# A change to a kernel

A Trainium2 kernel in raw Bass. Each change is traced through the code before it is run; then its result is given, and at the end why.

## The inputs

From the reference program:

~~~python
D_MODEL = 1024
BATCH = 1
SEQ = 256
DEPTH = 2
CTX_LEN = 256
GRID_W = 64
EPS = 1e-6
MLSTM_HEADS = 4
MLSTM_HEAD_DIM = D_MODEL // 8
MLSTM_WIDTH = MLSTM_HEADS * MLSTM_HEAD_DIM
MLSTM_CHUNK = 128
FORGET_BIAS = 4.0
SGU_GROUPS = 4
SGU_WIDTH = D_MODEL // 4
SGU_CHUNK = 128
CONV_WIDTH = D_MODEL // 4
CONV_K = 31
MIX_WIDTH = MLSTM_WIDTH + SGU_WIDTH + CONV_WIDTH
FFN_HIDDEN = int(math.ceil(8 * D_MODEL / 3 / 256)) * 256
Q_OFF = 0
K_OFF = MLSTM_WIDTH
V_OFF = 2 * MLSTM_WIDTH
O_OFF = 3 * MLSTM_WIDTH
GATE_OFF = 4 * MLSTM_WIDTH
SGU_OFF = GATE_OFF + 4 * MLSTM_HEADS
CONV_OFF = SGU_OFF + 2 * SGU_WIDTH
IN_COLS = CONV_OFF + 2 * CONV_WIDTH
HEAD_DIM = 64
N_HEADS = D_MODEL // HEAD_DIM
HEADS_A = N_HEADS // 2
HEADS_B = N_HEADS - HEADS_A
GQA_GROUP = 4
KV_A = HEADS_A // GQA_GROUP
KV_B = HEADS_B // GQA_GROUP
WINDOW = 128
Q_BLOCK = 128
HEADS_C = D_MODEL // (2 * HEAD_DIM)
FFN_HIDDEN_2 = ((8 * D_MODEL // 3 + 255) // 256) * 256
ROPE_THETA = 10000.0
NEG_INF = -1e30
def setup_inputs(seed=0):
    out = dict(first_inputs(seed))
    for name, value in second_inputs(seed + 1).items():
        if name != "x":
            out[name + "_2"] = value
    return out
def setup_inputs(seed=0):
    import zlib
    import numpy as np
    out = dict(_drawn_inputs(seed))
    spreads = {}
    factors = {'norm1_g': 5.265,
     'mlstm_g': 8.0,
     'sgu_ln_g': 8.0,
     'sgu_ln_b': 8.0,
     'sgu_b': 8.0,
     'conv_b': 8.0,
     'conv_ln_g': 8.0,
     'conv_ln_b': 8.0,
     'norm2_g': 6.511,
     'final_g': 2.76,
     'norm_mix_w_2': 8.0,
     'norm_ffn_w_2': 6.717,
     'ev_qn_a_2': 8.0,
     'ev_kn_a_2': 8.0,
     'ev_qn_b_2': 8.0,
     'ev_kn_b_2': 8.0,
     'ev_sink_a_2': 8.0,
     'od_qn_2': 8.0,
     'od_kn_2': 8.0,
     'od_lq1_2': 64.0,
     'od_lk1_2': 64.0,
     'od_lq2_2': 4.819,
     'od_lk2_2': 53.261,
     'od_subln_2': 64.0}
    for name, (base, spread) in spreads.items():
        noise = np.random.default_rng([zlib.crc32(name.encode()), seed]).standard_normal(out[name].shape)
        drawn = base * np.exp(spread * noise) if base else spread * noise
        out[name] = __import__('jax').numpy.asarray(drawn.astype(out[name].dtype))
    for name, factor in factors.items():
        out[name] = (out[name] * factor).astype(out[name].dtype)
    return out
~~~

## The kernel

This version passes the check below. Parts that the changes do not touch are left out, as marked.

~~~python
import math
import numpy as np
import concourse.bass as bass
from concourse import mybir
from concourse.alu_op_type import AluOpType as ALU
F32 = mybir.dt.float32
F32R = mybir.dt.float32r
ACT = mybir.ActivationFunctionType
AX = mybir.AxisListType
P = 128
D = 1024
KD = D // P
SEQ = 256
TOK = 2 * SEQ
TC = TOK // P
X, C = slice(0, SEQ), slice(SEQ, TOK)
EPS = 1e-6
GRID_W = 64
# ... lines 19 to 28 left out
SLOTS = 4
HUGE = 3.0e38
B_MOD, N1, N2 = 0, 48, 56
B_QKVO, B_SC, M_G, SL_G, SL_B, C_B, CL_G, CL_B, B_GATE = 64, 80, 88, 92, 94, 96, 98, 100, 102
QN_A, KN_A, QN_B, KN_B, SUB = 64, 65, 66, 67, 68
FINAL_G = 32
G_TAB, CW_TAB, L_TAB = 0, 1, (2, 3, 4, 5)
Q_T, K_T, V_T, O_T, U_T, SV_T, CA_T, CG_T = 0, 4, 8, 12, 16, 18, 20, 22
N_OUT = (TOK, SEQ, TOK, SEQ)
# ... lines 38 to 46 stand in the diff
        for part, count in parts:
            self.begin[part] = n
            self.begin[part, "end"] = n = n + count
    def at(self, part, i):
        return self.sem, self.begin[part] + i + 1
    def end(self, part):
        return self.sem, self.begin[part, "end"]
class Item:
    def __init__(self, w, row0, k, col0, c):
        self.src = w[row0:row0 + k * P, col0:col0 + c].rearrange("(k p) c -> p k c", p=P)
        self.k, self.c, self.tiles = k, c, c // P
class Plan:
# ... lines 59 to 64 stand in the diff
        A = self.A
        self.item, self.proj, self.outp, self.gu, self.down = [], {}, {}, {}, {}
        def add(*a):
            self.item.append(Item(*a))
            return len(self.item) - 1
        for L in range(4):
# ... lines 71 to 86 left out
        for it in self.item:
# ... lines 88 to 93 stand in the diff
            return nc.alloc_sbuf_tensor(name, list(shape), F32)
        self.ident, self.mean_d, self.mean_c = sb("ident", P, P), sb("mean_over_d", P, P), sb("mean_over_256", P, P)
        self.halves, self.swap = sb("mean_over_head_halves", P, P), sb("rope_swap", P, P)
        self.cos, self.sin = sb("cos", P, SEQ), sb("sin", P, SEQ)
        self.blocked, self.window = sb("blocked", P, 2, P), sb("window", P, 2, P)
        self.eps = sb("eps", P, 1)
        self.zrow, self.orow = sb("zeros_row", 64, P), sb("ones_row", 64, P)
        self.xT = sb("xT", P, KD, TOK)
        self.ring = sb("weight_slots", P, SLOTS, SLOT)
        self.w_high = nc.alloc_sbuf_tensor("weights_high", [P, 2, SLOT], F32R)
        self.w_low = nc.alloc_sbuf_tensor("weights_low", [P, 2, SLOT], F32R)
# ... lines 105 to 111 stand in the diff
        self.sgu_bb = sb("sgu_bias_rows", P, 2, 2, P)
# ... lines 113 to 120 stand in the diff
        self.SCR = SCR = 2048 + 2 * KD * TOK
        sb("arena", P, 24 * TOK + SCR + KD * TOK + 16)
        y_at = region + (24 * TOK + SCR) * 4
        scr_at = region + 24 * TOK * 4
        at = nc.alloc_sbuf_tensor_at
        self.yT = at("yT", [P, KD, TOK], F32, offset=y_at)
# ... lines 127 to 131 left out
        self.scr = at("scratch", [P, SCR], F32, offset=scr_at)
# ... lines 133 to 139 stand in the diff
        self.prod = self.scr[:, 2 * TOK:4 * TOK].rearrange("p (b n) -> p b n", b=2)
        self.gate_w = self.big[:, Q_T:Q_T + 2, :].rearrange("p a (b c) -> p (a b) c", c=P)
        yT, big = self.yT, self.big
# ... lines 143 to 160 left out
    def cut(self, at, *shapes):
        out = []
        for dims in shapes:
# ... lines 164 to 169 left out
            out.append(a)
            at += n
# ... lines 172 to 177 stand in the diff
    def signals(self):
        nc = self.nc
# ... lines 180 to 198 stand in the diff
        assert {p for p, _ in sums} == set(order)
        self.first_squared = S("first_squares_made", (0, 8))
        self.squared = S("squares_made", *((p, 8) for p in order if p != "first"))
        self.square_added = S("squares_added", *((p, 8) for p in order))
# ... lines 203 to 250 left out
        self.att_prod, self.att_out = S("attention_products", *((L, units[L]) for L in att)), S("attention_out", *((L, units[L]) for L in att))
# ... lines 252 to 269 stand in the diff
        pool.wait_ge(*m.gates_done.end(L))
        pool.memset(m.v_x[:, :, :, HD:W1], 1.0).then_inc(m.ones_set.sem, 1)
def tensor_program(m, pe):
    bank, ident, xT, yT, big = m.bank, m.ident, m.xT, m.yT, m.big
    h_high, h_low = m.h_high, m.h_low
    def mm(o, w, r, start, stop, shared=False):
        return pe.matmul(o, w, r, start=start, stop=stop, skip_group_check=shared)
    def mm3(o, w, x, start, stop):
        mm(o, w[0], x[0], start, False)
        mm(o, w[0], x[1], False, False)
        return mm(o, w[1], x[0], False, stop)
    def turn(o, a):
# ... lines 282 to 295 stand in the diff
        else:
# ... lines 297 to 305 stand in the diff
        c = slice(t * P, (t + 1) * P)
        if e >= 4:
            pe.wait_ge(*m.projected.at(L, e - 4))
# ... lines 309 to 322 stand in the diff
            projected_tile(L, e, n, lambda k: m.norm_low.at(("mix", L), 2 * k + 1))
# ... lines 324 to 337 left out
        for part in range(2):
# ... lines 339 to 393 left out
    def mlstm(L):
# ... lines 395 to 445 left out
        for e in range(10):
            if e < 8:
                weights_of(e, *units[e])
            if 1 <= e <= 8:
# ... lines 450 to 455 stand in the diff
                i = turn(bank[j][:, c * P:(c + 1) * P], m.H[:, c, j * HD:(j + 1) * HD])
            i.then_inc(m.post_turned.sem, 1)
    def mixer_out(L):
        n = N_OUT[L]
        per = n // SEQ
        for e in range(KD):
# ... lines 462 to 472 left out
# ... lines 473 to 487 stand in the diff
                    if p == 6:
                        pe.wait_ge(*m.added.at(("down", L, 0), per * (6 + 2 * t) - 1))
                    elif f >= 2:
                        pe.wait_ge(*(m.prod_made if side else m.silu_made).at(L, f - 2))
                    for k in range(KD):
                        if t == 0 and k in (0, KD // 2):
                            weights(g, k // (KD // 2))
                        if f == 0 and side == 0:
# ... lines 496 to 503 stand in the diff
        for f in range(KD):
# ... lines 505 to 516 left out
# ... lines 517 to 527 stand in the diff
# ... lines 528 to 531 left out
    def norm_rope(L, tiles, sq):
        def summed(e):
# ... lines 534 to 538 left out
        def rotated(e):
# ... lines 540 to 542 left out
            mm(bank[2 + e % 2][:, X], m.swap[:, :], big[:, tiles[e][0], X], True, True).then_inc(m.swapped.sem, 1)
        for e in range(len(tiles) + 2):
            if e < len(tiles):
# ... lines 546 to 551 stand in the diff
        def scores(e):
# ... lines 553 to 555 left out
            for a, (q, kk) in enumerate(u["maps"]):
# ... lines 557 to 561 left out
                if u["mask"] is not None:
                    at, which = u["mask"]
# ... lines 564 to 614 left out
    def odd_mixer(L):
# ... lines 616 to 626 left out
# ... lines 627 to 638 stand in the diff
        mlstm(L)
        mixer_out(L)
        if L == 1:
# ... lines 642 to 656 stand in the diff
# ... lines 657 to 675 left out
def vector_program(m, dve):
    bank, xT, yT, big, cols, rs = m.bank, m.xT, m.yT, m.big, m.cols, m.rs
    tt, ts, stt, column = dve.tensor_tensor, dve.tensor_scalar, dve.scalar_tensor_tensor, m.column
    def muladd(o, a, s, b, op0=ALU.mult, op1=ALU.add):
        return stt(out=o, in0=a, scalar=s, in1=b, op0=op0, op1=op1)
    def low_weights(g):
        it = m.item[g]
        w = it.k * it.c
        for q in range(2):
            c = slice(q * w // 2, (q + 1) * w // 2)
            dve.wait_ge(*m.high_made.at(0, 2 * g + q))
            tt(m.w_low[:, g % 2, c], m.ring[:, g % SLOTS, c], m.w_high[:, g % 2, c].bitcast(F32), ALU.subtract).then_inc(m.low_made.sem, 1)
# ... lines 688 to 727 stand in the diff
        if also:
            dve.wait_ge(*m.root.at(also, 1))
        dve.wait_ge(*m.gains.at(L, 2 * which + 1))
# ... lines 731 to 772 left out
        part = t[32 * d:32 * d + 32]
# ... lines 774 to 830 left out
    def conv_taps(L):
# ... lines 832 to 834 left out
        rows = SEQ // GRID_W
# ... lines 836 to 844 left out
        out, n, before = [], 2, [1] * len(chains_)
# ... lines 846 to 860 left out
    def conv_steps(L, taps, turn):
        for o, i_, t, before, at in taps:
            if at == turn:
                dve.wait_ge(*m.conv.at(L, before))
                muladd(o, i_, t, o).then_inc(m.conv.sem, 1)
# ... lines 866 to 878 stand in the diff
                elif e == 2:
                    gate_weights(L)
            else:
# ... lines 882 to 896 left out
                elif s in (13, 15):
# ... lines 898 to 905 stand in the diff
            layer_norm(L, 1, part, n)
    def mlstm(L):
# ... lines 908 to 970 left out
        for e in range(10):
            if e < 8:
                weights_of(e, *units[e])
            if 1 <= e <= 8:
# ... lines 975 to 980 stand in the diff
        tt(m.post_sq[:, 0:N, :], Hv, Hv, ALU.mult).then_inc(m.post_v.sem, 1)
        dve.wait_ge(*m.post_v.at(L, 0))
        dve.tensor_reduce(m.post_ms[:, 0:N], m.post_sq[:, 0:N, :], AX.X, ALU.add).then_inc(m.post_v.sem, 1)
# ... lines 984 to 988 left out
    def cut_y(L):
        n = N_OUT[L]
        for k in range(KD):
            dve.wait_ge(*m.y_high.at(L, k))
            tt(m.h_low[:, k, 0:n], yT[:, k, 0:n], m.h_high[:, k, 0:n].bitcast(F32), ALU.subtract).then_inc(m.y_low.sem, 1)
    def add_gated(part, f, b, L, gate, n):
        for v in range(n // SEQ):
            t = slice(v * SEQ, (v + 1) * SEQ)
# ... lines 997 to 1010 stand in the diff
            next_weights(gate)
# ... lines 1012 to 1020 stand in the diff
                dve.wait_ge(*m.tile_done.at(0, m.item[up].first_tile + t))
# ... lines 1022 to 1043 stand in the diff
        dve.tensor_copy(o, bank[b][:, :].rearrange("p (c q) -> p c q", c=TC)).then_inc(m.v_tokens.sem, 1)
    def norm_rope(L, tiles, gain_of, r_, t1):
# ... lines 1046 to 1050 left out
        def rotated(e):
# ... lines 1052 to 1056 left out
            tt(xx, xx, t1[:, e % 2, :], ALU.add).then_inc(m.rotated.sem, 1)
        for e in range(len(tiles) + 2):
            if 1 <= e <= len(tiles):
# ... lines 1060 to 1065 stand in the diff
        def scores(e):
# ... lines 1067 to 1158 left out
    def odd_mixer(L):
# ... lines 1160 to 1167 left out
        for k in range(KD):
# ... lines 1169 to 1171 left out
                dve.wait_ge(*m.sub_v.end(L))
# ... lines 1173 to 1210 stand in the diff
    def ln_exp_tables():
        act.preload_act_table_set("natural_log_exp_and_others")
    def high_weights(g):
        it = m.item[g]
        w = it.k * it.c
        act.wait_ge(m.slot_filled[g % SLOTS], 16 * (g // SLOTS + 1))
        if g >= 2:
            act.wait_ge(*m.tile_done.at(0, m.item[g - 2].last_tile))
        for q in range(2):
            c = slice(q * w // 2, (q + 1) * w // 2)
            F(m.w_high[:, g % 2, c], m.ring[:, g % SLOTS, c], ACT.Copy).then_inc(m.high_made.sem, 1)
# ... lines 1222 to 1235 stand in the diff
        F(yT[:, 2 + k % 4, t], xT[:, k, t], ACT.Square).then_inc(m.squared.sem, 1)
    def rstd(place, t, b=7):
        ln_exp_tables()
        act.wait_ge(*m.square_added.end(place))
        F(rs[:, t], bank[b][:, t], ACT.Ln, bias=m.eps[:, :]).then_inc(m.root.sem, 1)
        act.wait_ge(*m.root.at(place, 0))
# ... lines 1242 to 1257 stand in the diff
        act.wait_ge(*m.gates_done.end(L))
        F(g_, bank[7][0:64, :], ACT.Identity, bias=bias[0:64, :]).then_inc(m.gate_act.sem, 1)
        F(m.lf, bank[7][64:P, :], ACT.Identity, bias=bias[64:P, :]).then_inc(m.gate_act.sem, 1)
# ... lines 1261 to 1263 left out
        F(a, a, ACT.Exp, scale=-1.0).then_inc(m.gate_act.sem, 1)
        act.wait_ge(*m.gate_act.at(L, 3))
        F(a, a, ACT.Ln, bias=m.orow[:, 0:1]).then_inc(m.gate_act.sem, 1)
# ... lines 1267 to 1280 left out
    def layer_norm(L, which, part, n):
# ... lines 1282 to 1294 left out
        else:
            bias = column(L_TAB[L], (SL_B, CL_B)[which], 2)
# ... lines 1297 to 1307 left out
    def mlstm_projection(L):
        n, tab = N_OUT[L], L_TAB[L]
        normed(0, L, TOK)
# ... lines 1311 to 1322 stand in the diff
                projected_tile(L, e, f, big[:, tile, 0:n], n, bias=column(tab, B_SC + e))
# ... lines 1324 to 1330 left out
            else:
# ... lines 1332 to 1340 left out
                elif 9 <= s <= 11:
# ... lines 1342 to 1349 stand in the diff
        n = N_OUT[L]
# ... lines 1351 to 1354 left out
        for e in range(10):
# ... lines 1356 to 1359 left out
            if 1 <= e <= 8:
# ... lines 1361 to 1363 left out
                    act.wait_ge(*m.normal.at(L, (3 * ((e - 3) // 2), 3 * ((e - 3) // 2) + 1)[(e - 3) % 2]))
# ... lines 1365 to 1370 stand in the diff
        ms = m.post_ms[:, 0:nch * HEADS]
        act.wait_ge(*m.post_v.at(L, 1))
        F(ms, ms, ACT.Ln, bias=m.eps[:, :], scale=1.0 / HD).then_inc(m.post_s.sem, 1)
        act.wait_ge(*m.post_s.at(L, 4))
        F(ms, ms, ACT.Exp, scale=-0.5).then_inc(m.post_s.sem, 1)
# ... lines 1376 to 1380 left out
    def mixer_out(L):
        n = N_OUT[L]
        for e in range(KD):
            if e % 2 == 0:
# ... lines 1385 to 1392 stand in the diff
            next_weights(gate)
            for t in range(2):
                f = 2 * p + t
                local = f if p < 6 else f - 12
                if t == 1:
                    next_weights(up)
                act.wait_ge(*m.tile_done.at(0, m.item[gate].first_tile + t))
                if f >= 2:
                    act.wait_ge(*m.prod_made.at(L, f - 2))
# ... lines 1402 to 1425 stand in the diff
        down(L, 1, lambda f: square(("ffn", L), f, slice(0, n)))
        if L == 1:
            rstd("context", C, 6)
        rstd(("ffn", L), slice(0, n))
    def norm_rope(L, tiles, sq, r_, finished=None):
# ... lines 1431 to 1445 left out
        for e in range(len(tiles) + 2):
            if e < len(tiles):
                squares(e)
            if 1 <= e <= len(tiles):
# ... lines 1450 to 1455 stand in the diff
# ... lines 1456 to 1480 left out
    def even_mixer(L):
        normed(0, L, TOK)
        for e in range(12):
# ... lines 1484 to 1489 stand in the diff
                for h in range(2):
                    for half in range(2):
                        F(m.kd[64 * half:64 * half + 64, tile // 10, h, :], big[64 * h:64 * h + 64, tile, :],
                          ACT.Copy).then_inc(m.keys_spread.sem, 1)
# ... lines 1494 to 1498 left out
    def odd_mixer(L):
# ... lines 1500 to 1509 left out
        for k in range(KD):
# ... lines 1511 to 1527 stand in the diff
        cut_y(L)
        mixer_out(L)
        if L == 1:
# ... lines 1531 to 1547 stand in the diff
# ... lines 1548 to 1552 left out
def shape_constants():
# ... lines 1554 to 1557 left out
    swap = np.zeros((P, P), f)
# ... lines 1559 to 1580 left out
    rows = np.zeros((6, P, P), f)
# ... lines 1582 to 1584 left out
    for at, a in ((0, i["c"]), (8, i["c_ctx"]), (16, i["c_2"]), (24, i["c_ctx_2"]), (FINAL_G, i["final_g"])):
# ... lines 1586 to 1589 left out
        for at, a in ((B_MOD, i["b_mod"]), (N1, i["norm1_g"]), (N2, i["norm2_g"]), (M_G, i["mlstm_g"]), (SL_G, i["sgu_ln_g"]),
                      (SL_B, i["sgu_ln_b"]), (C_B, i["conv_b"]), (CL_G, i["conv_ln_g"]), (CL_B, i["conv_ln_b"])):
# ... lines 1592 to 1597 left out
        for at, a in ((B_MOD, i["mod_b_2"]), (N1, i["norm_mix_w_2"]), (N2, i["norm_ffn_w_2"])):
            put(t, at, a[l])
    for t, at, a in ((4, QN_A, "ev_qn_a_2"), (4, KN_A, "ev_kn_a_2"), (4, QN_B, "ev_qn_b_2"), (4, KN_B, "ev_kn_b_2"),
                     (5, QN_A, "od_qn_2"), (5, KN_A, "od_kn_2")):
# ... lines 1602 to 1604 left out
    halves = np.repeat(i["sgu_b"].reshape(2, 2, 2, P), 64, axis=2)
# ... lines 1606 to 1623 left out
    A = {n: nc.dram_tensor(n, a.shape, mybir.dt.from_np(a.dtype), kind="ExternalInput").ap() for n, a in arrays.items()}
# ... lines 1625 to 1629 left out
~~~

## The check

Each version is built for the chip and then run in the instruction-level simulator with its race detector on. The run must end, and the outputs must be finite and agree with the reference within bounds. A version can fail by a data race, a semaphore race, a deadlock, NaN or inf, wrong values, a read of memory that it has not written, or a refusal by the build. The simulator fills memory that was never written with NaN and refuses most reads of bytes that still belong to an earlier tile.

## Change 1, to the kernel above

~~~diff
--- before.py
+++ after.py
@@ -38,9 +38,8 @@
 N_TILES = (24, 24, 12, 24)
 STEPS = ((2, 3, 0, 1), (3, 2, 1, 0))
 G_, W_, E_, KW_ = (0, 0), (0, 64), (1, 0), (1, 64)
-MOD_PAIRS = 24
-CHAIN = 2 * KD
-EARLY = 8
+THIRD = 2048
+SIDES = 2
 class Signal:
     def __init__(self, nc, name, parts):
         self.sem, self.begin, n = nc.alloc_semaphore(name), {}, 0
@@ -59,6 +58,7 @@
     def __init__(self, nc, A, out):
         self.nc, self.A, self.out = nc, A, out
         self.items()
+        self.schedule()
         self.memory()
         self.signals()
     def items(self):
@@ -88,6 +88,32 @@
             it.first_tile = n
             n += it.tiles
             it.last_tile = n - 1
+    def schedule(self):
+        self.mod_steps, self.mod_turn, self.mod_end = {}, {}, {}
+        self.load_before = {}
+        places = [(("start", k), -1) for k in range(KD)]
+        places += [(("proj", 0, e), self.proj[0][e // 2]) for e in range(24) if e % 3 < 2]
+        for L, down0, down1 in ((0, range(0, 8, 2), range(6)), (2, (0, 4), ())):
+            if L == 2:
+                places += [(("mlstm", 1, e), self.proj[1][-1]) for e in range(1, 9)]
+                places += [(("proj", 2, e), self.proj[2][e // 2]) for e in range(1, 12, 2)]
+                places += [(("rope", 2, e), self.proj[2][-1]) for e in (0, 4)]
+            places += [(("hidden", L, f), self.gu[L, f // 2][1]) for f in range(12)]
+            places += [(("down", L, 0, f), self.down[L, 0][f]) for f in down0]
+            places += [(("hidden", L, f), self.gu[L, f // 2][1]) for f in range(12, 22)]
+            places += [(("down", L, 1, f), self.down[L, 1][f]) for f in down1]
+        assert len(places) == 4 * 3 * KD
+        for s, (place, g) in enumerate(places):
+            self.mod_steps.setdefault(place, []).append(s)
+            if s + SIDES < len(places) and s + SIDES >= KD:
+                before = g + 6 if g >= 0 else SLOTS
+                self.load_before.setdefault(before, []).append(s + SIDES)
+            if s % KD == KD - 1:
+                self.mod_end[place] = s // KD
+        turns = [("proj", 0, 11), ("proj", 0, 23), ("hidden", 0, 8), ("down", 0, 0, 7), ("hidden", 0, 20), ("down", 0, 1, 6),
+                 ("mlstm", 1, 9), ("rope", 2, 8), ("hidden", 2, 8), ("hidden", 2, 13), ("down", 2, 1, 0)]
+        for third, place in enumerate(turns):
+            self.mod_turn[place] = third + 1
     def memory(self):
         nc = self.nc
         def sb(name, *shape):
@@ -105,7 +131,7 @@
         self.cols = sb("parameter_columns", P, 6, P)
         self.mods = sb("modulation", P, 4, 2, 48)
         self.coef = sb("norm_gains", P, 2, 2, KD)
-        self.cvec = sb("condition_vectors", P, 2, KD, 2)
+        self.cvec = sb("condition_vectors", P, KD, 32)
         self.sgu_wT = sb("sgu_wT", P, 2, 4, P)
         self.gate_raw = sb("gate_weights_raw", P, 2, KD, 16)
         self.evac_scale = sb("projection_scales", P, 16)
@@ -113,8 +139,7 @@
         self.sinks, self.nsinks = sb("sinks", P, 8), sb("minus_sinks", P, 8)
         self.lams = sb("lambda", P, 8)
         self.rs = sb("rstd", P, TOK)
-        self.side = sb("modulation_slots", P, 2, KD, 256)
-        self.ones = sb("ones", P, 1)
+        self.side = sb("modulation_slots", P, SIDES, THIRD)
         self.decay = sb("state_decay", P, 2, TC, HEADS)
         self.carried_m, self.minus_end_m = sb("carried_maximum", 64, 5), sb("minus_maximum_at_end", 64, 4)
         region = nc.sbuf_base + (-nc.sbuf_base) % 64
@@ -133,7 +158,6 @@
         self.h_high = at("input_high", [P, KD, TOK], F32R, offset=scr_at + 2048 * 4)
         self.h_low = at("input_low", [P, KD, TOK], F32R, offset=scr_at + (2048 + KD * TOK) * 4)
         self.bank = [nc.alloc_psum_tensor(f"bank{b}", [P, 512], F32) for b in range(8)]
-        self.acc = [self.rs[:, X], self.rs[:, C]]
         self.lamv = self.big[:, 0, 0:5 * HEAD_DIM].rearrange("p (n q) -> p n q", n=5)
         self.t_ = self.yT[:, 0:2, :]
         self.silu = self.scr[:, 0:2 * TOK].rearrange("p (b n) -> p b n", b=2)
@@ -172,6 +196,10 @@
         return out
     def column(self, table, at, n=1):
         return self.cols[:, table, at:at + n]
+    def mod_bank(self, third):
+        return self.bank[(4, 5, 4, 5, 4, 5, 4, 4, 4, 5, 4, 5)[third]]
+    def mod_rows(self, third):
+        return self.scr[:, 0:TOK] if third == 0 else self.rs[:, :]
     def parts(self, g):
         it = self.item[g]
         return [w[:, g % 2, 0:it.k * it.c].rearrange("p (k c) -> p k c", k=it.k) for w in (self.w_high, self.w_low)]
@@ -180,19 +208,19 @@
         def S(name, *parts):
             return Signal(nc, name, parts)
         layers = range(4)
-        self.columns_in, self.input_in = S("columns_loaded", (0, 16)), S("input_loaded", (0, 32))
-        self.tables_in, self.context_in = S("tables_loaded", (0, 12 * 16)), S("next_context_loaded", (0, 16))
+        self.columns_in, self.input_in = S("columns_loaded", (0, 32)), S("input_loaded", (0, 32))
+        self.tables_in, self.context_in = S("tables_loaded", (0, 11 * 16)), S("next_context_loaded", (0, 16))
         self.slot_filled = [nc.alloc_semaphore(f"weight_slot_filled{s}") for s in range(SLOTS)]
-        self.side_filled = [nc.alloc_semaphore(f"modulation_slot_filled{s}") for s in range(2)]
+        self.side_filled = [nc.alloc_semaphore(f"modulation_slot_filled{s}") for s in range(SIDES)]
         self.stored = nc.alloc_semaphore("stored")
         self.high_made, self.low_made = S("weight_halves_high", (0, 2 * len(self.item))), S("weight_halves_low", (0, 2 * len(self.item)))
         self.tile_done = S("weight_tile_multiplied", (0, self.item[-1].last_tile + 1))
         self.consts, self.conditions = S("constants_set", (0, 8)), S("conditions_activated", (0, 4))
         self.params_v, self.lam_exp = S("parameters_derived", (0, 9)), S("lambda_exponents", (0, 2))
-        self.chain, self.summed = S("modulation_chain_steps", *((l, CHAIN * MOD_PAIRS) for l in layers)), S(
-            "modulation_pairs_summed", *((l, MOD_PAIRS) for l in layers))
-        self.biased, self.gains = S("modulation_pairs_biased", *((l, MOD_PAIRS) for l in layers)), S(
-            "norm_gains_made", *((l, 4) for l in layers))
+        self.stepped, self.mod_out, self.mod_turned = S("modulation_steps_multiplied", (0, 96)), S("modulation_rows_out", (0, 12)), S(
+            "modulation_turned", (0, 12))
+        self.biased, self.gains = S("modulation_thirds_biased", *((l, 3) for l in layers)), S(
+            "norm_gains_made", (0, 4), (1, 4), (2, 4), (3, 4))
         sums = [("first", 8), *[x for L in layers for x in (
             (("out", L), 8), *(() if L == 3 else ((("ffn", L), 8),)), *(((("context", 8), ("final", 8))) if L == 1 else ()))]]
         order = ["first", ("out", 0), ("ffn", 0), ("out", 1), "context", ("ffn", 1), "final", ("out", 2), ("ffn", 2), ("out", 3)]
@@ -252,18 +280,28 @@
         self.sub_v, self.sub_s = S("sub_norm_steps", (3, 10)), S("sub_norm_root", (3, 1))
         self.o_turned, self.o_scaled = S("attention_out_turned", (2, 8), (3, 8)), S("attention_out_scaled", (3, 8))
 def sync_program(m, sp):
-    for t, src in ((m.xT[:, :, X], "p_x"), (m.xT[:, :, C], "p_ctx")):
-        sp.dma_start(t, m.A[src]).then_inc(m.input_in.sem, 16)
-    for dst, name in ((m.sgu_wT, "p_sgu_wT"), (m.gate_raw, "p_gate_weights"), (m.sgu_bb, "p_sgu_bias_rows"), (m.sinks, "p_sinks"),
-                      (m.ident, "k_ident"), (m.halves, "k_halves"), (m.swap, "k_swap"), (m.cos, "k_cos"), (m.sin, "k_sin"),
-                      (m.blocked, "k_blocked"), (m.window, "k_window")):
-        sp.dma_start(dst[tuple([slice(None)] * len(dst.shape))], m.A[name]).then_inc(m.tables_in.sem, 16)
-    sp.dma_start(m.lamv[:, 0:4, :], m.A["p_lambda_vectors"]).then_inc(m.tables_in.sem, 16)
-    for g, it in enumerate(m.item):
+    def step(s):
+        third, k = divmod(s, KD)
+        w = (m.A["w_mod"], m.A["mod_w_2"])[third // 6][third // 3 % 2]
+        if s >= SIDES:
+            sp.wait_ge(*m.stepped.at(0, s - SIDES))
+        at = THIRD * (third % 3)
+        sp.dma_start(m.side[:, s % SIDES, :], w[k * P:(k + 1) * P, at:at + THIRD]).then_inc(m.side_filled[s % SIDES], 16)
+    def weights(g):
+        it = m.item[g]
         if g >= SLOTS:
             sp.wait_ge(*m.low_made.at(0, 2 * (g - SLOTS) + 1))
         s = g % SLOTS
         sp.dma_start(m.ring[:, s, 0:it.k * it.c].rearrange("p (k c) -> p k c", k=it.k), it.src).then_inc(m.slot_filled[s], 16)
+    for s in range(SIDES):
+        step(s)
+    weights(0)
+    for s in range(SIDES, KD):
+        step(s)
+    for g in range(1, len(m.item)):
+        for s in m.load_before.get(g, ()):
+            step(s)
+        weights(g)
 def pool_program(m, pool):
     for L in range(2):
         pool.wait_ge(*m.tile_done.at(0, m.item[m.proj[L][-1]].last_tile))
@@ -282,14 +320,28 @@
         return pe.transpose(o, a, ident[0:a.shape[0], 0:a.shape[0]])
     def weights(g, half):
         pe.wait_ge(*m.low_made.at(0, 2 * g + half))
-    def sums(l4, q):
-        pe.wait_ge(*m.chain.at(l4, CHAIN * (q + 1) - 1))
-        if q >= 2:
-            pe.wait_ge(*m.biased.at(l4, q - 2))
-        for t in range(2):
-            for v in range(2):
-                i = mm(bank[4 + q % 2][:, 2 * t + v:2 * t + v + 1], m.acc[v][:, t * P:(t + 1) * P], m.ones[:, :], True, True)
-        i.then_inc(m.summed.sem, 1)
+    def mod_step(s):
+        third, k = divmod(s, KD)
+        pe.wait_ge(m.side_filled[s % SIDES], 16 * (s // SIDES + 1))
+        if k == 0:
+            pe.wait_ge(*m.conditions.at(0, 3 if third >= 6 else 1))
+            if third >= 2:
+                pe.wait_ge(*m.biased.at(0, third - (1 if third in (7, 8) else 2)))
+        for j in range(4):
+            i = mm(m.mod_bank(third)[32 * j:32 * j + 32, :], m.cvec[:, k, :], m.side[:, s % SIDES, 512 * j:512 * j + 512], k == 0, k == KD - 1)
+        i.then_inc(m.stepped.sem, 1)
+    def mod_turn(third):
+        picked = ident[:, :].rearrange("p (j r) -> p j r", j=4)[:, :, 0:2]
+        rows = m.mod_rows(third)
+        pe.wait_ge(*m.mod_out.at(0, third))
+        for c in range(4):
+            i = mm(m.mod_bank(third)[:, 8 * c:8 * c + 8].rearrange("p (j v) -> p j v", j=4), rows[:, c * P:(c + 1) * P], picked, True, True)
+        i.then_inc(m.mod_turned.sem, 1)
+    def modulate(*place):
+        if place in m.mod_turn:
+            mod_turn(m.mod_turn[place])
+        for s in m.mod_steps.get(place, ()):
+            mod_step(s)
     def add_square(place, k, t, b=7):
         if place == "first":
             pe.wait_ge(*m.first_squared.at(0, k))
@@ -297,9 +349,6 @@
             pe.wait_ge(*m.squared.at(place, k))
         slot = (m.slot_of[place] + k) % 4
         mm(bank[b][:, t], m.mean_d[:, :], yT[:, 2 + slot, t], k == 0, k == KD - 1).then_inc(m.square_added.sem, 1)
-    def modulation_step(s):
-        if s % 3 == 2:
-            sums(0, EARLY + s // 3)
     def projected_tile(L, e, n, ready):
         g, t = m.proj[L][e // 2], e % 2
         hi, lo = m.parts(g)
@@ -309,14 +358,11 @@
         for k in range(KD):
             if t == 0 and k in (0, KD // 2):
                 weights(g, k // (KD // 2))
-            if L == 0 and k == KD // 2 and 2 * e < 3 * (MOD_PAIRS - EARLY):
-                modulation_step(2 * e)
             if e == 0:
                 pe.wait_ge(*ready(k))
             i = mm3(bank[e % 4][:, 0:n], (hi[:, k, c], lo[:, k, c]), (h_high[:, k, 0:n], h_low[:, k, 0:n]), k == 0, k == KD - 1)
         i.then_inc(m.tile_done.sem, 1)
-        if L == 0 and 2 * e + 1 < 3 * (MOD_PAIRS - EARLY):
-            modulation_step(2 * e + 1)
+        modulate("proj", L, e)
     def mlstm_projection(L):
         n = N_OUT[L]
         for e in range(8):
@@ -450,6 +496,7 @@
                 states_of(e - 1, *units[e - 1])
             if 2 <= e:
                 output_of(e - 2, *units[e - 2])
+            modulate("mlstm", L, e)
         pe.wait_ge(*m.post_v.end(L))
         for j in range(HEADS):
             for c in range(nch):
@@ -473,15 +520,15 @@
             i.then_inc(m.tile_done.sem, 1)
             if e:
                 add_square(("out", L), e - 1, slice(0, n))
+            modulate("out", L, e)
         add_square(("out", L), KD - 1, slice(0, n))
-    def hidden(L, pairs, l4):
+    def hidden(L, pairs):
         n = N_OUT[L]
         per = n // SEQ
         for p in pairs:
             gate, up = m.gu[L, p]
             for t in range(2):
                 f, c = 2 * p + t, slice(t * P, (t + 1) * P)
-                qs = () if l4 is None else (20 + 2 * t, 21 + 2 * t) if p == 10 else (f,)
                 for side, g in enumerate((gate, up)):
                     hi, lo = m.parts(g)
                     b = bank[2 * t + side]
@@ -496,8 +543,7 @@
                             pe.wait_ge(*m.norm_low.at(("ffn", L), per * (k + 1) - 1))
                         i = mm3(b[:, 0:n], (hi[:, k, c], lo[:, k, c]), (h_high[:, k, 0:n], h_low[:, k, 0:n]), k == 0, k == KD - 1)
                     i.then_inc(m.tile_done.sem, 1)
-                    for q in qs[:-1] if side == 0 else qs[-1:]:
-                        sums(l4, q)
+                modulate("hidden", L, f)
     def down(L, part, place):
         n, nk, tile0 = N_OUT[L], (12, 10)[part], 12 * part
         per = n // SEQ
@@ -517,11 +563,12 @@
             i.then_inc(m.tile_done.sem, 1)
             if place and f:
                 add_square(place, f - 1, slice(0, n))
-    def feed_forward(L, l4):
+            modulate("down", L, part, f)
+    def feed_forward(L):
         n = N_OUT[L]
-        hidden(L, range(6), l4)
+        hidden(L, range(6))
         down(L, 0, None)
-        hidden(L, range(6, 11), l4)
+        hidden(L, range(6, 11))
         down(L, 1, ("ffn", L) if L < 3 else None)
         if L < 3:
             add_square(("ffn", L), KD - 1, slice(0, n))
@@ -546,6 +593,7 @@
                 summed(e)
             if 2 <= e:
                 rotated(e - 2)
+            modulate("rope", L, e)
     def attend(L, units, Pb, PT, width):
         s_banks, t_banks, o_banks = (0, 1, 2, 7), (3, 4), (5, 6)
         maps = len(units[0]["maps"])
@@ -627,12 +675,13 @@
         pe.wait_ge(*m.sub_v.end(L))
         from_tokens(L, m.od_o, 2)
     pe.wait_ge(*m.consts.end(0))
-    for q in range(EARLY):
-        if q == 4:
-            pe.wait_ge(*m.input_in.end(0))
-            for k in range(KD):
-                add_square("first", k, slice(0, TOK))
-        sums(0, q)
+    for k in range(KD):
+        mod_step(k)
+        if 2 <= k < 6:
+            for q in range(2):
+                add_square("first", 2 * (k - 2) + q, slice(0, TOK))
+    pe.wait_ge(*m.columns_in.end(0))
+    mod_turn(0)
     pe.wait_ge(*m.tables_in.end(0))
     for L in range(2):
         mlstm_projection(L)
@@ -642,15 +691,15 @@
             pe.wait_ge(*m.context_in.end(0))
             for k in range(KD):
                 add_square("context", k, C, 6)
-        feed_forward(L, (1, 2)[L])
+        feed_forward(L)
     for k in range(KD):
         add_square("final", k, X, 5)
     even_mixer(2)
     mixer_out(2)
-    feed_forward(2, 3)
+    feed_forward(2)
     odd_mixer(3)
     mixer_out(3)
-    feed_forward(3, None)
+    feed_forward(3)
 def even_tiles(m):
     return [(t, TOK) for t in (4, 0, 1, 2, 3, 10, 6, 7, 8, 9)]
 def odd_tiles(m):
@@ -688,40 +737,21 @@
     def next_weights(g):
         if g + 1 < len(m.item):
             low_weights(g + 1)
-    def chains(l4, q):
-        blk, p = l4 // 2, l4 * MOD_PAIRS + q
-        dve.wait_ge(m.side_filled[p % 2], 16 * (p // 2 + 1))
-        if p:
-            dve.wait_ge(*m.summed.at(0, p - 1))
-        w = m.side[:, p % 2, :, :]
-        for k in range(KD):
-            for v in range(2):
-                c = m.cvec[:, blk, k, v:v + 1]
-                if k:
-                    dve.wait_ge(*m.chain.at(0, CHAIN * p + 2 * (k - 1) + v))
-                    i = muladd(m.acc[v], w[:, k, :], c, m.acc[v])
-                else:
-                    i = ts(m.acc[v], w[:, k, :], c, None, ALU.mult)
-                i.then_inc(m.chain.sem, 1)
-    def bias(l4, q):
-        dve.wait_ge(*m.summed.at(l4, q))
-        o = m.mods[:, l4, :, 2 * q:2 * q + 2].rearrange("p v t -> p t v")
-        b = cols[:, L_TAB[l4], B_MOD + 2 * q:B_MOD + 2 * q + 2].unsqueeze(2).to_broadcast([P, 2, 2])
-        tt(o, bank[4 + q % 2][:, 0:4].rearrange("p (t v) -> p t v", t=2), b, ALU.add).then_inc(m.biased.sem, 1)
+    def bias(third):
+        l4, at = third // 3, 16 * (third % 3)
+        dve.wait_ge(*m.mod_turned.at(0, third))
+        o = m.mods[:, l4, :, at:at + 16].rearrange("p v (j c) -> p c j v", j=4)
+        b = cols[:, L_TAB[l4], B_MOD + at:B_MOD + at + 16].rearrange("p (j c) -> p c j", j=4).unsqueeze(3).to_broadcast([P, 4, 4, 2])
+        tt(o, m.mod_bank(third)[:, 0:32].rearrange("p (c j v) -> p c j v", c=4, j=4), b, ALU.add).then_inc(m.biased.sem, 1)
+    def modulate(*place):
+        if place in m.mod_turn:
+            bias(m.mod_turn[place])
     def gains(l4, which):
         at, s = ((N1, 8), (N2, 32))[which]
-        dve.wait_ge(*m.biased.at(l4, EARLY - 1 if which == 0 else MOD_PAIRS - 1))
+        dve.wait_ge(*m.biased.at(l4, 2 * which))
         for v in range(2):
             muladd(m.coef[:, which, v, :], m.mods[:, l4, v, s:s + KD], 1.0, column(L_TAB[l4], at, KD), ALU.add,
                    ALU.mult).then_inc(m.gains.sem, 1)
-    def modulation_step(s):
-        q = EARLY + s // 3
-        if s % 3 == 0:
-            chains(0, q)
-        elif s % 3 == 2:
-            bias(0, q)
-            if q == MOD_PAIRS - 1:
-                gains(0, 1)
     def normed(which, L, n, place, also=None):
         part, per = (("mix", "ffn")[which], L), n // SEQ
         dve.wait_ge(*m.root.at(place, 1))
@@ -866,13 +896,10 @@
     def mlstm_projection(L):
         n = N_OUT[L]
         normed(0, L, TOK, "first" if L == 0 else ("ffn", 0))
-        early = 3 * (MOD_PAIRS - EARLY) if L == 0 else 0
         taps = conv_taps(L)
         for e in range(24):
             if e % 2 == 0:
                 next_weights(m.proj[L][e // 2])
-            if 2 * e < early:
-                modulation_step(2 * e)
             if e < 8:
                 if e == 1 and L == 0:
                     rest_of_parameters()
@@ -898,8 +925,7 @@
                     spatial_gating(L, (s - 13) // 2, n)
                 if s < 10:
                     conv_steps(L, taps, s)
-            if 2 * e + 1 < early:
-                modulation_step(2 * e + 1)
+            modulate("proj", L, e)
             if e == 7:
                 conv_first(L, n)
         for part in range(2):
@@ -975,6 +1001,7 @@
                 states_of(e - 1, *units[e - 1])
             if 2 <= e:
                 output_of(e - 2, *units[e - 2])
+            modulate("mlstm", L, e)
         N = nch * HEADS
         Hv = m.H.rearrange("p c (h q) -> p (c h) q", h=HEADS)[:, 0:N, :]
         dve.wait_ge(*m.normal.end(L))
@@ -997,14 +1024,17 @@
             muladd(xT[:, f, t], b[:, t], m.mods[:, L, v, gate + f:gate + f + 1], xT[:, f, t]).then_inc(m.added.sem, 1)
     def mixer_out(L):
         n = N_OUT[L]
-        dve.wait_ge(*m.biased.end(L))
+        dve.wait_ge(*m.biased.at(L, 1))
         for e in range(KD):
             g = m.outp[L][e // 2]
             if e % 2 == 0:
                 next_weights(g)
             dve.wait_ge(*m.tile_done.at(0, m.item[g].first_tile + e % 2))
             add_gated(("out", L), e, bank[e % 4], L, 16, n)
-    def hidden(L, pairs, l4):
+            modulate("out", L, e)
+            if e == KD - 2 and L in (0, 2):
+                gains(L, 1)
+    def hidden(L, pairs):
         n = N_OUT[L]
         for p in pairs:
             gate, up = m.gu[L, p]
@@ -1012,9 +1042,6 @@
             for t in range(2):
                 f = 2 * p + t
                 local = f if p < 6 else f - 12
-                qs = () if l4 is None else (20 + 2 * t, 21 + 2 * t) if p == 10 else (f,)
-                for q in qs:
-                    chains(l4, q)
                 if t == 1:
                     next_weights(up)
                 dve.wait_ge(*m.silu_made.at(L, f))
@@ -1022,22 +1049,23 @@
                 tt(m.prod[:, t, 0:n], m.silu[:, t, 0:n], bank[2 * t + 1][:, 0:n], ALU.mult).then_inc(m.prod_made.sem, 1)
                 dve.wait_ge(*m.hid_high.at(L, f))
                 tt(m.a_low[:, local, 0:n], m.prod[:, t, 0:n], m.a_high[:, local, 0:n].bitcast(F32), ALU.subtract).then_inc(m.hid_low.sem, 1)
-                for q in qs:
-                    bias(l4, q)
+                modulate("hidden", L, f)
     def down(L, part):
         for f in range(KD):
             g = m.down[L, part][f]
             next_weights(g)
             dve.wait_ge(*m.tile_done.at(0, m.item[g].last_tile))
             add_gated(("down", L, part), f, bank[f % 4], L, 40, N_OUT[L])
-    def feed_forward(L, l4):
+            modulate("down", L, part, f)
+            if part and f == KD - 2 and L < 3:
+                gains(L + 1, 0)
+                if L in (0, 2):
+                    gains(L + 1, 1)
+    def feed_forward(L):
         normed(1, L, N_OUT[L], ("out", L))
-        hidden(L, range(6), l4)
+        hidden(L, range(6))
         down(L, 0)
-        hidden(L, range(6, 11), l4)
-        if l4 is not None:
-            gains(l4, 0)
-            gains(l4, 1)
+        hidden(L, range(6, 11))
         down(L, 1)
     def to_tokens(L, i, o, b):
         dve.wait_ge(*m.v_turned.at(L, i))
@@ -1060,6 +1088,7 @@
                 scaled(e - 1)
             if 2 <= e:
                 rotated(e - 2)
+            modulate("rope", L, e)
     def attend(L, units, Pb, PT, st, width):
         maps = len(units[0]["maps"])
         s_banks, t_banks, o_banks = (0, 1, 2, 7), (3, 4), (5, 6)
@@ -1173,38 +1202,35 @@
             ts(i_, bank[4 + k % 4][:, X], column(L_TAB[L], SUB), 1.0 - LAM_INIT, ALU.mult, ALU.mult).then_inc(m.o_scaled.sem, 1)
             dve.wait_ge(*m.y_high.at(L, k))
             tt(m.h_low[:, k, X], i_, m.h_high[:, k, X].bitcast(F32), ALU.subtract).then_inc(m.y_low.sem, 1)
-    for t, value in ((m.mean_d, 1.0 / D), (m.mean_c, 1.0 / 256), (m.eps, EPS), (m.zrow, 0.0), (m.orow, 1.0), (m.ones, 1.0),
+    for t, value in ((m.mean_d, 1.0 / D), (m.mean_c, 1.0 / 256), (m.eps, EPS), (m.zrow, 0.0), (m.orow, 1.0), (m.cvec, 0.0),
                      (m.evac_scale, 1.0)):
-        dve.memset(t[:, :], value).then_inc(m.consts.sem, 1)
+        dve.memset(t[tuple([slice(None)] * len(t.shape))], value).then_inc(m.consts.sem, 1)
     dve.wait_ge(*m.consts.at(0, 6))
     dve.memset(m.evac_scale[:, K_T:K_T + 4], HD ** -0.5).then_inc(m.consts.sem, 1)
-    dve.wait_ge(*m.conditions.end(0))
-    for q in range(EARLY):
-        chains(0, q)
-        if q == 4:
-            dve.wait_ge(*m.input_in.end(0))
-            for k in range(KD):
-                if k >= 4:
-                    dve.wait_ge(*m.square_added.at("first", k - 4))
-                tt(yT[:, 2 + k % 4, :], xT[:, k, :], xT[:, k, :], ALU.mult).then_inc(m.first_squared.sem, 1)
-        bias(0, q)
+    dve.wait_ge(*m.input_in.end(0))
+    for k in range(KD):
+        if k >= 4:
+            dve.wait_ge(*m.square_added.at("first", k - 4))
+        tt(yT[:, 2 + k % 4, :], xT[:, k, :], xT[:, k, :], ALU.mult).then_inc(m.first_squared.sem, 1)
+    low_weights(0)
+    dve.wait_ge(*m.columns_in.end(0))
+    bias(0)
     gains(0, 0)
-    low_weights(0)
     for L in range(2):
         mlstm_projection(L)
         mlstm(L)
         cut_y(L)
         mixer_out(L)
-        feed_forward(L, (1, 2)[L])
+        feed_forward(L)
     dve.wait_ge(*m.root.at(("ffn", 1), 1))
     for k in range(KD):
         muladd(xT[:, k, X], xT[:, k, X], column(G_TAB, FINAL_G + k), rs[:, X], ALU.mult, ALU.mult).then_inc(m.final_scaled.sem, 1)
     even_mixer(2)
     mixer_out(2)
-    feed_forward(2, 3)
+    feed_forward(2)
     odd_mixer(3)
     mixer_out(3)
-    feed_forward(3, None)
+    feed_forward(3)
 def scalar_program(m, act):
     bank, xT, yT, big, cols, rs = m.bank, m.xT, m.yT, m.big, m.cols, m.rs
     F, column = act.activation, m.column
@@ -1222,14 +1248,17 @@
     def next_weights(g):
         if g + 1 < len(m.item):
             high_weights(g + 1)
-    def fetch(l4, q):
-        if q >= MOD_PAIRS:
+    def condition(blk):
+        for v in range(2):
+            F(m.cvec[:, :, v], column(G_TAB, 16 * blk + 8 * v, KD), ACT.Silu).then_inc(m.conditions.sem, 1)
+    def modulate(*place):
+        if place not in m.mod_end:
             return
-        w, p = (m.A["w_mod"], m.A["mod_w_2"])[l4 // 2][l4 % 2], l4 * MOD_PAIRS + q
-        if p >= 2:
-            act.wait_ge(*m.chain.at(0, CHAIN * (p - 1) - 1))
-        src = w[:, 256 * q:256 * q + 256].rearrange("(k p) c -> p k c", p=P)
-        act.dma_start(m.side[:, p % 2, :, :], src).then_inc(m.side_filled[p % 2], 16)
+        third = m.mod_end[place]
+        act.wait_ge(*m.stepped.at(0, KD * third + KD - 1))
+        F(m.mod_rows(third), m.mod_bank(third)[:, :], ACT.Copy).then_inc(m.mod_out.sem, 1)
+        if third == 5:
+            condition(1)
     def square(place, k, t):
         if k >= 4:
             act.wait_ge(*m.square_added.at(place, k - 4))
@@ -1242,16 +1271,13 @@
         F(rs[:, t], rs[:, t], ACT.Exp, scale=-0.5).then_inc(m.root.sem, 1)
     def normed(which, L, n):
         part, per = (("mix", "ffn")[which], L), n // SEQ
-        act.wait_ge(*m.biased.at(L, EARLY - 1 if which == 0 else MOD_PAIRS - 1))
+        act.wait_ge(*m.biased.at(L, 2 * which))
         for i in range(KD * per):
             k, v = i // per, i % per
             t = slice(v * SEQ, (v + 1) * SEQ)
             act.wait_ge(*m.norm_t.at(part, i))
             F(m.h_high[:, k, t], m.t_[:, k % 2, t], ACT.Identity,
               bias=m.mods[:, L, v, 24 * which + k:24 * which + k + 1]).then_inc(m.norm_high.sem, 1)
-    def modulation_step(s):
-        if s % 3 == 2:
-            fetch(0, EARLY + s // 3 + 2)
     def gate_activations(L):
         ln_exp_tables()
         g_, a, bias = m.r1[0:64, :], m.r2[0:64, :], column(L_TAB[L], B_GATE)
@@ -1311,12 +1337,9 @@
         if L == 1:
             act.wait_ge(*m.norm_low.end(("mix", 1)))
             act.dma_start(xT[:, :, C], m.A["p_ctx_2"]).then_inc(m.context_in.sem, 16)
-        early = 3 * (MOD_PAIRS - EARLY) if L == 0 else 0
         for e in range(24):
             if e % 2 == 0:
                 next_weights(m.proj[L][e // 2])
-            if 2 * e < early:
-                modulation_step(2 * e)
             if e < 8:
                 tile = U_T + e
                 f = ACT.Gelu_apprx_tanh if tile < CA_T else ACT.Identity if tile < CG_T else ACT.Sigmoid
@@ -1342,8 +1365,7 @@
                     layer_norm(L, 0, s - 9, n)
                 elif s in (12, 14):
                     sgu_tokens(L, (s - 12) // 2, n)
-            if 2 * e + 1 < early:
-                modulation_step(2 * e + 1)
+            modulate("proj", L, e)
         for part in range(3):
             layer_norm(L, 1, part, n)
     def mlstm(L):
@@ -1365,6 +1387,7 @@
                 for q in range(nch // 2):
                     i = F(m.hx[:, d, 2 * q:2 * q + 2, :], bank[3 + q][:, 0:2 * W1].rearrange("p (c q) -> p c q", c=2), ACT.Copy)
                 i.then_inc(m.intra_out.sem, 1)
+            modulate("mlstm", L, e)
         for j in range(HEADS):
             F(big[:, O_T + j, 0:n], big[:, O_T + j, 0:n], ACT.Sigmoid).then_inc(m.post_s.sem, 1)
         ln_exp_tables()
@@ -1385,8 +1408,9 @@
                 next_weights(m.outp[L][e // 2])
             act.wait_ge(*m.added.at(("out", L), (n // SEQ) * (e + 1) - 1))
             square(("out", L), e, slice(0, n))
+            modulate("out", L, e)
         rstd(("out", L), slice(0, n))
-    def hidden(L, pairs, l4):
+    def hidden(L, pairs):
         n = N_OUT[L]
         for p in pairs:
             gate, up = m.gu[L, p]
@@ -1402,24 +1426,20 @@
                 F(m.silu[:, t, 0:n], bank[2 * t][:, 0:n], ACT.Silu).then_inc(m.silu_made.sem, 1)
                 act.wait_ge(*m.prod_made.at(L, f))
                 F(m.a_high[:, local, 0:n], m.prod[:, t, 0:n], ACT.Copy).then_inc(m.hid_high.sem, 1)
-                if l4 is not None:
-                    for q in (20 + 2 * t, 21 + 2 * t) if p == 10 else (f,):
-                        fetch(l4, q + 2)
+                modulate("hidden", L, f)
     def down(L, part, after=None):
         for f in range(KD):
             next_weights(m.down[L, part][f])
             if after:
                 act.wait_ge(*m.added.at(("down", L, part), (N_OUT[L] // SEQ) * (f + 1) - 1))
                 after(f)
-    def feed_forward(L, l4):
+            modulate("down", L, part, f)
+    def feed_forward(L):
         n = N_OUT[L]
         normed(1, L, n)
-        if l4 is not None:
-            fetch(l4, 0)
-            fetch(l4, 1)
-        hidden(L, range(6), l4)
+        hidden(L, range(6))
         down(L, 0)
-        hidden(L, range(6, 11), l4)
+        hidden(L, range(6, 11))
         if L == 3:
             down(L, 1, lambda f: act.dma_start(m.out[:, f, :], xT[:, f, X]).then_inc(m.stored, 16))
             return
@@ -1450,6 +1470,7 @@
                 root(e - 1)
             if 2 <= e and finished:
                 finished(e - 2, tiles[e - 2][0])
+            modulate("rope", L, e)
     def attend(L, units, Pb, PT, st):
         maps = len(units[0]["maps"])
         s_banks = (0, 1, 2, 7)
@@ -1484,6 +1505,7 @@
             if e % 2 == 0:
                 next_weights(m.proj[L][e // 2])
             projected_tile(L, e, ACT.Copy, big[:, e, :], TOK)
+            modulate("proj", L, e)
         def spread_keys(e, tile):
             if tile in (4, 10):
                 act.wait_ge(*m.rotated.at(L, 3 * e + 2))
@@ -1511,17 +1533,20 @@
             act.wait_ge(*m.o_scaled.at(L, k))
             F(m.h_high[:, k, X], m.scr[:, (k % 4) * SEQ:(k % 4 + 1) * SEQ], ACT.Copy).then_inc(m.y_high.sem, 1)
     act.dma_start(cols[:, :, :], m.A["p_columns"]).then_inc(m.columns_in.sem, 16)
-    for q in range(2):
-        fetch(0, q)
+    act.dma_start(m.ident[:, :], m.A["k_ident"]).then_inc(m.columns_in.sem, 16)
+    for t, src in ((xT[:, :, X], "p_x"), (xT[:, :, C], "p_ctx")):
+        act.dma_start(t, m.A[src]).then_inc(m.input_in.sem, 16)
+    for dst, name in ((m.gate_raw, "p_gate_weights"), (m.sgu_wT, "p_sgu_wT"), (m.sgu_bb, "p_sgu_bias_rows"), (m.sinks, "p_sinks"),
+                      (m.halves, "k_halves"), (m.swap, "k_swap"), (m.cos, "k_cos"), (m.sin, "k_sin"),
+                      (m.blocked, "k_blocked"), (m.window, "k_window")):
+        act.dma_start(dst[tuple([slice(None)] * len(dst.shape))], m.A[name]).then_inc(m.tables_in.sem, 16)
+    act.dma_start(m.lamv[:, 0:4, :], m.A["p_lambda_vectors"]).then_inc(m.tables_in.sem, 16)
     act.wait_ge(*m.columns_in.end(0))
-    for blk in range(2):
-        for v in range(2):
-            F(m.cvec[:, blk, :, v], column(G_TAB, 16 * blk + 8 * v, KD), ACT.Silu).then_inc(m.conditions.sem, 1)
-    for q in range(EARLY):
-        fetch(0, q + 2)
-    act.wait_ge(*m.summed.at(0, EARLY - 1))
+    act.wait_ge(*m.consts.at(0, 5))
+    condition(0)
     rstd("first", slice(0, TOK))
     high_weights(0)
+    modulate("start", KD - 1)
     for L in range(2):
         mlstm_projection(L)
         mlstm(L)
@@ -1531,17 +1556,17 @@
             act.wait_ge(*m.context_in.end(0))
             for k in range(KD):
                 square("context", k, C)
-        feed_forward(L, (1, 2)[L])
+        feed_forward(L)
     for k in range(KD):
         act.wait_ge(*m.final_scaled.at(0, k))
         square("final", k, X)
     rstd("final", X, 5)
     even_mixer(2)
     mixer_out(2)
-    feed_forward(2, 3)
+    feed_forward(2)
     odd_mixer(3)
     mixer_out(3)
-    feed_forward(3, None)
+    feed_forward(3)
     act.wait_ge(m.stored, KD * 16)
 def program(nc, A, out):
     m = Plan(nc, A, out)
~~~

### Trace

1. Hunks in order.
- Constants: `MOD_PAIRS`, `CHAIN` and `EARLY` go; `THIRD = 2048` and `SIDES = 2` arrive.
- `schedule()`: places for 96 steps (`mod_steps`, `mod_end`), `mod_turn`, `load_before`.
- Memory: `cvec` becomes [P, 8, 32], `side` [P, 2, 2048]; `ones` and `acc` go. `mod_bank` uses banks 4 and 5, `mod_rows` uses `scr` or `rs`.
- Signals: `stepped` 96, `mod_out` 12, `mod_turned` 12, `biased` 3 per layer; `columns_in` 32, `tables_in` 176.
- Sync queue: steps interleaved with weight items; tables move to the scalar queue.
- Tensor: `mod_step`, `mod_turn` and `modulate` at proj, mlstm, out, hidden, down and rope; new start.
- Vector: `bias(third)`, `gains` moved, new `modulate`, new start.
- Scalar: `condition`, `modulate` evacuating a bank, new start and loads.

2. Space. `side` was 2*8*256 = 4096 floats and is now 2*2048 = 4096. `cvec` goes from 2*8*2 = 32 floats to 256, while `ones` goes. Growth is under 1 KiB per partition.

3. Start-up waits. The memset tuple puts `cvec` at index 5, and ACT waits `consts.at(0, 5)` (value 6) before `condition(0)` writes columns 0 and 1; columns 2 to 31 stay zero. `condition(0)` gives `conditions` 2, and `mod_step(0)` waits `conditions.at(0, 1)`, value 2. `tables_in` has ten tables plus the lambda load: 11*16 agrees. `columns_in` has two loads: 32 agrees. `ident` is read in `mod_turn(0)` after `columns_in.end(0)`. Each reader has its writer.

4. Is the four-way matmul legal? Output `[32*j:32*j+32, :]` is 512 fp32, one bank, with stationary `cvec[:, k, :]` of 32 columns. The Trainium skill's PSUM page says `first_mm` clears the bits of the bank on the quadrants that matmul writes, so `k == 0` on quadrant 1 leaves quadrant 0 alone. Groups in four quadrants coexist.

5. Loads against steps. Steps 0, 1, then item 0, then steps 2..7. Step 2 waits `stepped.at(0, 0)`. For s = 6, g = -1 gives `before = 4`, so step 8 precedes `weights(4)` and waits step 6; items 1 to 3 need no wait. For s = 8 (item 0) step 10 precedes item 6, which waits for the low half of item 2. Step 10 waits only step 8, multiplied at ("proj", 0, 0). No loop appears there.

6. Start order on PE. It runs mod_step 0..7, with squares 0..7 between steps 2 and 6. DVE makes squares 4..7 after `square_added` of k - 4, so squares 0 and 1 after step 2 feed 4 and 5. ACT does `rstd("first")`, `high_weights(0)`, then `modulate("start", 7)`, waiting `stepped` 8. DVE `bias(0)` follows `low_weights(0)`. PE `mod_turn(0)` then waits `mod_out` 1. All of these are reachable.

7. Is `rs` overwritten while in use? Third 1 ends at ("proj", 0, 10). ACT writes `rs` after `stepped` 16, which PE reaches after tile 10, which follows every `norm_low` of ("mix", 0); the DVE reads of `rs` precede those. For third 6, ACT copies at ("down", 0, 1, 5) and PE turns at ("down", 0, 1, 6), before `add_square(("ffn", 0), 7)`, whose completion gates `rstd`. Matmuls finish in program order, so that write is held back. Whether the omitted layer-norm lines use `rs` is left out.

8. Bank reuse. Third 2 (bank 4) waits `biased` of third 0. Third 7 (bank 4) waits third 6 and third 8 waits third 7, matching the list `4, 4, 4`. Third 9 is on bank 5, last used among the thirds by third 5; it waits third 7, which is later. Whether omitted attention, rope or mlstm lines touch 4 or 5 at those moments is not shown.

9. Do the turn places fall after the thirds end? `modulate` on PE does, in this order, `if place in m.mod_turn: mod_turn(m.mod_turn[place])` and then `for s in m.mod_steps.get(place, ()): mod_step(s)`. A third's turn must therefore sit at a place strictly after its last step. Count of places:
- start: s 0..7, third 0.
- proj 0, e % 3 < 2: 0,1,3,4,6,7,9,10 are s 8..15, ending at e = 10, with turn 1 at 11. 12,13,15,16,18,19,21,22 are s 16..23, ending at 22, with turn 2 at 23.
- hidden 0, f 0..7: s 24..31, turn 3 at f = 8. f 8..11 and down 0,2,4,6: s 32..39, ending at down f = 6, turn 4 at 7.
- hidden 12..19: s 40..47, turn 5 at 20. hidden 20, 21 and down part 1 f 0..5: s 48..55, turn 6 at f = 6.
- mlstm 1, e 1..8: s 56..63, turn 7 at e = 9.
- proj 2, e 1,3,5,7,9,11 and rope 0, 4: s 64..71, turn 8 at rope 8.
- hidden 2, f 0..7: s 72..79, turn 9 at f = 8.

10. Third 10 holds s 80..87. `hidden 2` f 8, 9, 10, 11 are s 80..83. For L = 2, `down0` is `(0, 4)`: s 84, 85. Then f 12 is s 86 and f 13 is s 87. The rest, f 14..21, is s 88..95, which agrees with the assert of 96. So `mod_end[("hidden", 2, 13)] = 10`, while the tenth entry of `turns` is `("hidden", 2, 13)`, giving `mod_turn = 10` at that same place.

11. The consequence on PE at ("hidden", 2, 13): `mod_turn(10)` runs first and does `pe.wait_ge(*m.mod_out.at(0, 10))`, value 11. The eleventh `mod_out` increment comes from ACT at the same place, after `act.wait_ge(*m.stepped.at(0, KD * third + KD - 1))` = `stepped.at(0, 87)`, value 88. The only increment to 88 is `mod_step(87)`, queued on PE behind the waiting turn. Could another instruction raise `stepped`? Only `mod_step` does, once per s, and 87 steps precede. PE waits on ACT and ACT on PE.

12. Neighbours: DVE at that place waits `mod_turned` 11 and stalls as well; SP stops behind `low_made`. Third 11, ending at f = 21 with its turn at ("down", 2, 1, 0), would have been in order, but is never reached.

13. Weighing: the loads, banks and row buffers traced do not fail on the printed lines. The circular wait between `mod_out` 11 and `stepped` 88 in layer 2's hidden loop holds on every schedule. The forecast is that the kernel hangs there.

Verdict before the run: it deadlocks (chance of passing: 3 in 100).

### Result

The version deadlocked.

~~~text
DeadlockException: Deadlock detected!
simulate(): machine quiescent with 40 timeline(s) still parked — deadlock:
  core 0 I-16510: parked on SemWait { wait: SyncWait { sync_type: semaphore, id: 120, ant_name: Some("modulation_turned"), wait_mode: sem_ge_imm, wait_value: Some(11), wait_reg: None }, receive_overhead_ns: 7 }
  core 0 I-19649: parked on SemWait { wait: SyncWait { sync_type: semaphore, id: 118, ant_name: Some("modulation_steps_multiplied"), wait_mode: sem_ge_imm, wait_value: Some(88), wait_reg: None }, receive_overhead_ns: 8 }
  core 0 I-521: parked on SemWait { wait: SyncWait { sync_type: semaphore, id: 118, ant_name: Some("modulation_steps_multiplied"), wait_mode: sem_ge_imm, wait_value: Some(88), wait_reg: None }, receive_overhead_ns: 0 }
  core 0 I-9436: parked on SemWait { wait: SyncWait { sync_type: semaphore, id: 119, ant_name: Some("modulation_rows_out"), wait_mode: sem_ge_imm, wait_value: Some(11), wait_reg: None }, receive_overhead_ns: 29 }
[cut]
~~~

## Trying a fix

Steps 10 and 11 found it. `modulation_rows_out` 11 is PE's wait in `mod_turn(10)`; `modulation_steps_multiplied` 88 is wanted by ACT, and by SP for step 89; `modulation_turned` 11 is DVE's. The turn needs a place after `("hidden", 2, 13)`; the other ten already have one.

~~~diff
--- before.py
+++ after.py
@@ -112,5 +112,5 @@
                 self.mod_end[place] = s // KD
         turns = [("proj", 0, 11), ("proj", 0, 23), ("hidden", 0, 8), ("down", 0, 0, 7), ("hidden", 0, 20), ("down", 0, 1, 6),
-                 ("mlstm", 1, 9), ("rope", 2, 8), ("hidden", 2, 8), ("hidden", 2, 13), ("down", 2, 1, 0)]
+                 ("mlstm", 1, 9), ("rope", 2, 8), ("hidden", 2, 8), ("hidden", 2, 14), ("down", 2, 1, 0)]
         for third, place in enumerate(turns):
             self.mod_turn[place] = third + 1
~~~

PE now multiplies step 87 at f = 13, ACT copies the bank, and the turn at f = 14 finds its rows. Step 88 follows that turn, uses bank 5 and needs only `biased` 10. The next write of `rs` waits for `stepped` 96, after the turn. No count or space changes. The remaining risk is layer 3, which never ran to its end, where left-out lines may touch banks 4 and 5; its printed waits on `biased` and `gains` agree. Chance of passing: 88 in 100.

The patched version passed the check.

The run confirms that moving the one turn entry removes the hang and that the left-out lines show no fault in the simulator; the patched version was not run on a chip. It cures the fault, adds no order beyond what the turn needs and gives up none of the change. One phrase of the forecast is false: step 88 "needs only `biased` 10". `mod_step(88)` also waits on `m.side_filled` and on `m.conditions.at(0, 3)`.

## Why change 1 failed

The deciding rule comes from the code: one instruction stream cannot pass its own wait, so a wait must not depend on work queued behind it in the same stream. Before the change, `sums` on TensorE waited only on `chain` and on an older `biased`, never for a result of its own later matmuls. By the same cycle a chip would hang too (not run).

The trace in hindsight. The forecast was right, and by the real cause. Steps 10 and 11 decided it.

One phrase is false. Step 12: "SP stops behind `low_made`". Step 89 is put into `load_before` at the weight item of step 87's place plus 6, and waits on `m.stepped.at(0, 87)`. VectorE makes the low half needed for the load before it at `t == 1`, through `next_weights(up)`, ahead of its blocked `bias(10)`. SP therefore stops on `stepped`.

Step 7 left the omitted layer-norm lines open and step 8 the omitted attention, rope and mlstm lines. The patched version, which changes only the one turn entry, shows no failure there in the simulator.

To carry over. When work on one engine is spread over a schedule of places, and each group's follow-up waits on another engine that waits for the group's last step, number the steps by hand and check that the follow-up is queued after that last step. A shared place is a hang if the follow-up is issued first.
